# A change to a kernel

A Trainium2 kernel in raw Bass for eight cores. Each change is traced through the code before it is run; then its result is given, and at the end why.

## The inputs

From the reference program:

~~~python
D_MODEL = 2048
BATCH = 4
SEQ = 2048
DEPTH = 1
SSM_WIDTH = D_MODEL // 2
SSM_GROUP = 16
SSM_GROUPS = SSM_WIDTH // SSM_GROUP
SSM_STATE = 64
DT_MIN = 0.001
DT_MAX = 0.1
POOL_WIDTH = D_MODEL // 2
POOL_WINDOWS = (2, 4, 8, 16)
POOL_GROUP = POOL_WIDTH // len(POOL_WINDOWS)
N_BRANCH = 2
IN_WIDTH = SSM_WIDTH + POOL_WIDTH + N_BRANCH * D_MODEL
D_FF = 4 * D_MODEL
N_MOD = 6
LN_EPS = 1e-5
ALPHA = (2.0 * DEPTH) ** 0.25
BETA = (8.0 * DEPTH) ** -0.25
def setup_inputs(seed: int = 0) -> dict:
    key = jax.random.key(seed)
    ks = jax.random.split(key, 26)
    f32 = jnp.float32
    L = DEPTH
    def nrm(k, shape, scale):
        return jax.random.normal(k, shape, f32) * scale
    n_idx = jnp.arange(SSM_STATE, dtype=f32)
    return {
        'x': nrm(ks[0], (BATCH, SEQ, D_MODEL), 1.0),
        'c': nrm(ks[1], (BATCH, D_MODEL), 1.0),
        'w_ada': nrm(ks[2], (L, D_MODEL, N_MOD * D_MODEL), 0.5 * D_MODEL ** -0.5),
        'b_ada': nrm(ks[3], (L, N_MOD * D_MODEL), 0.02),
        'w_in': nrm(ks[4], (L, D_MODEL, IN_WIDTH), D_MODEL ** -0.5),
        'lam_re': -0.5 + nrm(ks[5], (L, SSM_GROUPS, SSM_STATE), 0.01),
        'lam_im': math.pi * n_idx + nrm(ks[6], (L, SSM_GROUPS, SSM_STATE), 0.01),
        'log_dt': jax.random.uniform(ks[7], (L, SSM_GROUPS), f32,
                                     math.log(DT_MIN), math.log(DT_MAX)),
        'ssm_b_re': nrm(ks[8], (L, SSM_GROUPS, SSM_STATE, SSM_GROUP), (2.0 * SSM_GROUP) ** -0.5),
        'ssm_b_im': nrm(ks[9], (L, SSM_GROUPS, SSM_STATE, SSM_GROUP), (2.0 * SSM_GROUP) ** -0.5),
        'ssm_c_re': nrm(ks[10], (L, SSM_GROUPS, SSM_GROUP, SSM_STATE), (2.0 * SSM_STATE) ** -0.5),
        'ssm_c_im': nrm(ks[11], (L, SSM_GROUPS, SSM_GROUP, SSM_STATE), (2.0 * SSM_STATE) ** -0.5),
        'ssm_d': nrm(ks[12], (L, SSM_WIDTH), 1.0),
        'w_glu_val': nrm(ks[13], (L, SSM_WIDTH, D_MODEL), BETA * SSM_WIDTH ** -0.5),
        'w_glu_gate': nrm(ks[14], (L, SSM_WIDTH, D_MODEL), SSM_WIDTH ** -0.5),
        'w_pool': nrm(ks[15], (L, len(POOL_WINDOWS), POOL_GROUP, POOL_GROUP), POOL_GROUP ** -0.5),
        'pool_scale': 1.0 + nrm(ks[16], (L, POOL_WIDTH), 0.1),
        'w_pool_out': nrm(ks[17], (L, POOL_WIDTH, D_MODEL), BETA * POOL_WIDTH ** -0.5),
        'w_out': nrm(ks[18], (L, D_MODEL, D_MODEL), BETA * D_MODEL ** -0.5),
        'ln1_g': 1.0 + nrm(ks[19], (L, D_MODEL), 0.02),
        'ln1_b': nrm(ks[20], (L, D_MODEL), 0.02),
        'w_ff1': nrm(ks[21], (L, D_MODEL, D_FF), D_MODEL ** -0.5),
        'w_ff2': nrm(ks[22], (L, D_FF, D_MODEL), BETA * D_FF ** -0.5),
        'ln2_g': 1.0 + nrm(ks[23], (L, D_MODEL), 0.02),
        'ln2_b': nrm(ks[24], (L, D_MODEL), 0.02),
    }
~~~

## The kernel

This version passes the check below. Parts that the changes do not touch are left out, as marked.

~~~python
import numpy as np
from contextlib import ExitStack
import concourse.bass as bass
import concourse.mybir as mybir
from concourse.bass_utils import run_bass_kernel_spmd
F32 = mybir.dt.float32
BF16 = mybir.dt.bfloat16
I32 = mybir.dt.int32
ALU = mybir.AluOpType
AF = mybir.ActivationFunctionType
AX = mybir.AxisListType
D = 2048
T = 1024
DFF = 8192
KB = 1024
ALPHA = float(2.0 ** 0.25)
EPS = 1e-5
TWO_PI = float(2.0 * np.pi)
SIN_SCALE = TWO_PI * 0.9999995
# ... lines 20 to 30 stand in the diff
        return [(f, half) for f in range(8) for half in range(2)] + rest
    if qd:
        return [(f, half) for f in range(16) for half in range(2)]
    head = [(f, 0) for f in range(8)] + [(f, 1) for f in range(8)]
    return head + [(f, half) for f in range(8, 16) for half in range(2)]
def last_ff2_order():
    return [(nb, j) for j in (0, 1) for nb in range(3)] + [(3, 0), (3, 1)] + [(nb, j) for j in range(2, 8) for nb in range(4)]
def ff2_order(qd):
    return last_ff2_order() if qd == 3 else [(nb, j) for nb in range(4) for j in range(8)]
class Psum:
    def __init__(self):
        self.at = {}
        self.uses = [0] * 8
        self.turn = 0
        self.skip = None
    def claim(self, *key):
        b = self.turn
        if b == self.skip:
            b = (b + 1) % 8
        self.turn = (b + 1) % 8
        self.at[key] = (b, self.uses[b])
        self.uses[b] += 1
def psum_plan():
# ... lines 54 to 82 left out
        if j:
            for n2 in range(2):
                p.claim("uo", j - 1, n2)
    for b in range(8):
        p.claim("ugo", b)
        p.claim("so", b, 0)
        p.claim("so", b, 1)
        for g2 in range(2):
            p.claim("xc", b, g2)
            p.claim("tu", b, g2)
        for name in s5_ada(b):
            p.claim(*name)
        p.claim("z", b)
    for k8 in range(8):
# ... lines 97 to 117 stand in the diff
    for nb in range(4):
        for j in range(4, 8):
            p.claim("wo", nb, j)
            if j == 6:
                for q in range(4):
                    p.claim("tr2", nb, q)
    for qd in range(4):
        for n, (f, half) in enumerate(ff1_order(qd)):
            p.claim("f1", qd, f, half)
            if qd == 0 and n in (0, 2, 4, 6):
                for q in range(4):
                    p.claim("tr2", 4 + n // 2, q)
        for nb, j in ff2_order(qd):
            p.claim("f2", qd, nb, j)
    return p.at
def weight_plan():
    order = [(("ada", i), i % 2) for i in range(8)] + [(("wu", 0), 0), (("wu", 1), 1)]
    order += [(name, n % 2) for n, name in enumerate(S5_ADA + [("wq", 0), ("wq", 1)])]
# ... lines 136 to 142 stand in the diff
    ring = [(kind, qd, k) for qd in (1, 2, 3) for kind in ("f1", "f2") for k in range(4)]
    ring.remove(("f2", 3, 1))
    order += [(name, (2, 0, 1)[n % 3]) for n, name in enumerate(ring)]
    order.insert(-2, (("f2", 3, 1), 4))
    got, reach, holder = {}, [0] * 5, [None] * 5
    holder[3] = ("gb", 3)
    holder[4] = ("f1 first half",)
    for name, b in order:
        reach[b] += 32 if name[0] == "glu" else 16
        got[name] = (b, reach[b], holder[b])
        holder[b] = name
    return got
def last_group(name):
    kind = name[0]
    if kind == "ada":
        return ("ada",)
    if kind in ("adac", "g1", "g2"):
# ... lines 160 to 164 left out
    if kind == "wpool":
        return ("pw", 7, 1)
    if kind == "glu":
        return ("gate", name[1], 7)
    if kind in ("ga", "po", "gb"):
# ... lines 170 to 177 left out
def wsrc(w, r0, nrows, c0, ncols):
    return w[r0:r0 + nrows, c0:c0 + ncols].rearrange("(kc p) n -> p kc n", p=128)
def build():
    nc = bass.Bass("TRN2", target_bir_lowering=False)
    def din(name, shape, dt=F32):
        return nc.dram_tensor(name, list(shape), dt, kind="ExternalInput").ap()
    x_own = din("x_own", [T, D])
    x_prev = din("x_prev", [T, D])
    c_row = din("c_row", [D])
    flag_d = din("flag", [128, 1])
    w_ada = din("w_ada", [D, 6 * D])
    b_ada = din("b_ada", [1, 6 * D])
    w_in = din("w_in", [D, 6144])
# ... lines 191 to 198 left out
    w_val = din("w_glu_val", [1024, D])
    w_gate = din("w_glu_gate", [1024, D])
    w_pool = din("w_pool", [1024, 256])
    pool_scale = din("pool_scale", [1024])
    w_pool_out = din("w_pool_out", [1024, D])
    w_out = din("w_out", [D, D])
    ln1_g = din("ln1_g", [1, D])
    ln1_b = din("ln1_b", [1, D])
    w_ff1 = din("w_ff1", [D, DFF])
    w_ff2 = din("w_ff2", [DFF, D])
    ln2_g = din("ln2_g", [1, D])
    ln2_b = din("ln2_b", [1, D])
# ... lines 211 to 215 left out
    out_d = nc.dram_tensor("out", [T, D], F32, kind="ExternalOutput").ap()
# ... lines 217 to 219 left out
    with es:
        def sb(shape, dtype, name):
            return es.enter_context(nc.sbuf_tensor("s_" + name, list(shape), dtype))
# ... lines 223 to 236 left out
        pscale = sb([128, 8], F32, "pscale")
# ... lines 238 to 250 left out
        bank_free = [sem("bank_free%d" % i) for i in range(8)]
# ... lines 252 to 286 left out
        pooled_rdy = sem("pooled_rdy")
# ... lines 288 to 302 left out
        BIG, RB = 64 * KB, 152 * KB
        def carve(base, off, n, dt):
            return at_kb(base + off, n, dt)
        def fb(b):
            return bank[b][:]
# ... lines 308 to 351 left out
        class ScanTiles:
            def __init__(self, region, base):
# ... lines 354 to 361 left out
                self.zt = carve(region, base + 20608, 2048, BF16).rearrange("p (j q g2 h) -> p j q g2 h", j=8, q=4, g2=2)
# ... lines 363 to 372 left out
        qsT = carve(BIG, 16 * KB, 16 * KB, BF16).rearrange("p (k n) -> p k n", k=8)
# ... lines 374 to 377 left out
        mg1 = [at_kb((186 + 2 * i) * KB, 2 * KB, F32) for i in range(4)]
        mg2 = [at_kb(o * KB, 2 * KB, F32) for o in (164, 166, 184, 194)]
# ... lines 380 to 391 left out
        def full(e, *key):
            b, n = at[key]
            e.wait_ge(bank_full[b], n + 1)
            return b
        def evicted(e, *keys):
            most = {}
            for key in keys:
                b, n = at[key]
                most[b] = max(most.get(b, 0), n + 1)
            for b in sorted(most):
                e.wait_ge(bank_free[b], most[b])
# ... lines 403 to 408 left out
        def pe_program(t):
            def claim(*key):
                b, n = at[key]
                if n:
                    t.wait_ge(bank_free[b], n)
                return b
            def group(key, n, lhs, rhs, cols=512):
                b = claim(*key)
                for kc in range(n):
                    i = t.matmul(fb(b)[:, 0:cols], lhsT=lhs(kc), rhs=rhs(kc), start=(kc == 0), stop=(kc == n - 1))
                i.then_inc(bank_full[b], 1)
            def weights(*name):
                i, reach, _ = wat[name]
                t.wait_ge(w_ld[i], reach)
                return wb[i]
            def tr32(b, col0, in_ap, npart):
                return t.transpose(out=fb(b)[:, col0:col0 + npart], in_=in_ap, identity=identf[0:npart, 0:npart])
            def ada_columns(*name):
                w = weights(*name)
                b = claim(*name)
                for m in range(4):
                    for kc in range(16):
                        i = t.matmul(fb(b)[:, m:m + 1], lhsT=w[:, kc, m * 128:(m + 1) * 128], rhs=crep[:, kc, 0:1], start=(kc == 0), stop=(kc == 15))
                i.then_inc(bank_full[b], 1)
            def ada_row(*name):
                w = weights(*name)
                group(name, 16, lambda kc: crep[:, kc, :], lambda kc: w[:, kc, :])
# ... lines 436 to 464 left out
            def matrices_in():
                t.wait_ge(mats_rdy, 1)
                for r in range(2):
                    for g8 in range(4):
                        b = claim("minT", r, g8)
                        for gi in range(8):
                            i = t.transpose(out=bb(b)[:, gi * 128:(gi + 1) * 128], in_=Rm[r][:, g8 * 8 + gi, :], identity=identb[:])
                        i.then_inc(bank_full[b], 1)
            def toeplitz(g4):
                pr = slice(64 * (g4 % 2), 64 * (g4 % 2) + 64)
                b = claim("toep", g4)
                for gi in range(4):
                    gq = (g4 // 2) * 4 + gi
                    cols = slice(gi * 128, (gi + 1) * 128)
                    t.matmul(fb(b)[:, cols], lhsT=Rm[0][pr, gq, :], rhs=Cre[pr, gq, :], start=True, stop=False)
                    i = t.matmul(fb(b)[:, cols], lhsT=Rm[1][pr, gq, :], rhs=Cimn[pr, gq, :], start=False, stop=True)
                i.then_inc(bank_full[b], 1)
            for n in range(8):
                w = weights("ada", n).rearrange("p a b -> p (a b)").rearrange("p (k n) -> p k n", k=4)
                for m in range(16):
                    for kc in range(4):
                        i = t.matmul(fb(ab)[:, 16 * n + m:16 * n + m + 1], lhsT=w[:, kc, m * 128:(m + 1) * 128],
# ... lines 487 to 503 left out
            def u_rows(kind, j, h, w):
                for n2 in range(2):
                    group((kind, j, n2), 16, lambda kc: h[:, kc, :], lambda kc: w[n2][:, kc, :])
            def scan_in(kind, b8, U, tm):
# ... lines 508 to 510 left out
                for gi in range(8):
                    i = t.transpose(out=bb(b)[:, gi * 128:(gi + 1) * 128], in_=U[:, 8 * b8 + gi].rearrange("p i h -> p (i h)"), identity=identb[:])
                i.then_inc(bank_full[b], 1)
                evicted(t, ("ug" + kind, b8))
                for ri in range(2):
                    b = claim("s" + kind, b8, ri)
                    for gi in range(4):
                        for g2 in range(2):
                            rows = slice(64 * g2, 64 * g2 + 64)
                            i = t.matmul(fb(b)[rows, gi * 128:(gi + 1) * 128], lhsT=MinT[:, 4 * b8 + gi, ri, rows], rhs=tm.ug[:, 2 * gi + g2, :], start=True, stop=True)
                    i.then_inc(bank_full[b], 1)
            wu = [weights("wu", 0), weights("wu", 1)]
# ... lines 523 to 540 left out
            stage_end(t, 2, pe_end)
            for b8 in range(8):
                scan_in("o", b8, Uown, to)
                for g2 in range(2):
                    pr = slice(64 * g2, 64 * g2 + 64)
                    b = claim("xc", b8, g2)
                    t.wait_ge(x_rdy, b8 + 1)
                    for gi in range(4):
                        cols = slice(gi * 128, (gi + 1) * 128)
                        t.matmul(fb(b)[:, cols], lhsT=to.xre[pr, gi, :], rhs=Cre[pr, 4 * b8 + gi, :], start=True, stop=False)
                        i = t.matmul(fb(b)[:, cols], lhsT=to.xim[pr, gi, :], rhs=Cimn[pr, 4 * b8 + gi, :], start=False, stop=True)
                    i.then_inc(bank_full[b], 1)
                    b = claim("tu", b8, g2)
                    for gi in range(4):
# ... lines 555 to 564 stand in the diff
                    i = t.transpose(out=bb(b)[:, j * 128:(j + 1) * 128], in_=to.zt[:, j].rearrange("p q g h -> p (q g h)"), identity=identb[:])
                i.then_inc(bank_full[b], 1)
            stage_end(t, 3, pe_end)
            for k8 in range(8):
                w = weights("wq", k8 // 4)
                ms = slice((k8 % 4) * 128, (k8 % 4 + 1) * 128)
                for half in range(2):
                    group(("uq", k8, half), 16, lambda kc: w[:, kc, ms], lambda kc: HT[:, kc, half * 512:(half + 1) * 512])
# ... lines 573 to 585 stand in the diff
                    evicted(t, ("z", 7))
                for i in range(8):
# ... lines 588 to 597 stand in the diff
                for i in range(8):
                    m, hs = i // 2, slice((i % 2) * 512, (i % 2 + 1) * 512)
                    group(("po", mb, i), 8, lambda kc: w[:, kc, m * 128:(m + 1) * 128], lambda kc: qsT[:, kc, hs])
                w = weights("gb", mb)
# ... lines 602 to 609 stand in the diff
                for m in range(16):
                    if nb == 0 and j == 0 and m % 12 == 0:
                        t.wait_ge(merged_rdy, 24 if m == 0 else 32)
                    i = t.matmul(fb(b), lhsT=merged[:, j, m, :], rhs=w[:, m, :], start=(m == 0), stop=(m == 15))
                i.then_inc(bank_full[b], 1)
            def norm_transposes(j):
                t.wait_ge(norm_rdy, j + 1)
                transposes("tr2", j, nb2[j % 2], 4)
            for nb in range(4):
                for j in range(4):
                    w_out_group(nb, j)
            for nb in range(4):
                for j in range(4, 8):
                    w_out_group(nb, j)
                    if j == 6:
                        norm_transposes(nb)
            for qd in range(4):
                for n, (f, half) in enumerate(ff1_order(qd)):
                    w = weights("f1", qd, f // 4)
# ... lines 629 to 631 left out
                    group(("f1", qd, f, half), 16, lambda kc: w[:, kc, fs], lambda kc: h2T[:, 4 * half:4 * half + 4, kc, :])
                    if qd == 0 and n in (0, 2, 4, 6):
                        norm_transposes(4 + n // 2)
                for n, (nb, j) in enumerate(ff2_order(qd)):
                    w = weights("f2", qd, nb)
                    b = claim("f2", qd, nb, j)
                    for f in range(16):
                        if n == 0 and f in (0, 12):
                            t.wait_ge(act_rdy, 32 * qd + (24 if f == 0 else 32))
                        i = t.matmul(fb(b), lhsT=aT[:, f, j * 128:(j + 1) * 128], rhs=w[:, f, :], start=(f == 0), stop=(f == 15))
                    i.then_inc(bank_full[b], 1)
        def act_program(s):
# ... lines 644 to 650 left out
            small(bcA[2][0:32, :], sc_re.rearrange("(gq g2) o p -> gq (g2 o p)", g2=2), bc_ld[2])
            small(bcA[3][0:32, :], sc_im.rearrange("(gq g2) o p -> gq (g2 o p)", g2=2), bc_ld[3])
# ... lines 653 to 656 left out
            small(bst[0:32, :], b_ada[0, 0:2 * D].rearrange("(r p) -> r p", p=128), vec_ld)
            small(bst[32:64, :], b_ada[0, 3 * D:5 * D].rearrange("(r p) -> r p", p=128), vec_ld)
            b = full(s, "c")
            s.activation(out=cact, in_=fb(b)[:, 0:16], func=AF.Silu).then_inc(bank_free[b], 1)
# ... lines 661 to 666 left out
            trig(1, 1, out=m8[:], in_=a_t, func=AF.Exp, scale=8.0)
            trig(2, 2, out=magn, in_=kdec, func=AF.Exp, scale=-1.0)
            trig(3, 2, out=mag, in_=kdec, func=AF.Exp)
            trig(4, 3, out=LTs, in_=msin, func=AF.Sin, scale=-SIN_SCALE)
            trig(5, 4, out=LTc, in_=mcos, func=AF.Sin, scale=-SIN_SCALE, bias=HALF_PI)
            trig(6, 5, out=TS, in_=whole, func=AF.Sin, scale=-SIN_SCALE)
            trig(7, 6, out=TC, in_=TC, func=AF.Sin, scale=-SIN_SCALE, bias=HALF_PI)
            for r in range(2):
                for g8 in range(4):
                    b = full(s, "minT", r, g8)
                    s.activation(out=MinT[:, g8 * 8:(g8 + 1) * 8, r, :], in_=bb(b).rearrange("p (g m) -> p g m", g=8), func=AF.Copy).then_inc(bank_free[b], 1)
            def deviation(k):
                j = k % 8
                s.wait_ge(var_rdy, k + 1)
                s.activation(out=sdv[:, j:j + 1], in_=mv[:, j, 1:2], func=AF.Sqrt, bias=EPS).then_inc(std_rdy, 1)
            def evict_transposes(kind, j, dst, scale, bias):
                for q in (0, 2):
                    b = full(s, kind, j, q)
                    for kk in range(4):
                        kc = 4 * q + kk
                        i = s.activation(out=dst(kc), in_=bb(b)[:, kk * 128:(kk + 1) * 128], func=AF.Identity, scale=scale[:, kc:kc + 1], bias=bias[:, kc:kc + 1])
                    i.then_inc(bank_free[b], 1)
            def modulated(kind, j, dst):
                b = full(s, kind, j, 0)
                for kc in range(8):
                    i = s.activation(out=dst(kc), in_=bb(b)[:, kc * 128:(kc + 1) * 128], func=AF.Identity, scale=sc1p[:, kc:kc + 1], bias=modA[:, 0, kc:kc + 1])
                i.then_inc(bank_free[b], 1)
            def normal(k, kind):
# ... lines 695 to 698 left out
                s.activation(out=nbf[j % 2], in_=xt[k % 3], func=AF.Identity, scale=rstd[:, j:j + 1], bias=nmr[:, j:j + 1]).then_inc(nbf_rdy, 1)
            def evict_u(kind, j, U):
                b = full(s, kind, j, 0)
                s.activation(out=U[:, 0:32, j, :], in_=fb(b).rearrange("p (g h) -> p g h", g=32), func=AF.Copy).then_inc(bank_free[b], 1)
            def evict_ug(kind, b8, tm):
# ... lines 704 to 708 left out
                s.activation(out=tm.ug.rearrange("p g c -> p (g c)"), in_=bb(b), func=AF.Copy).then_inc(bank_free[b], 1)
# ... lines 710 to 744 left out
            for b8 in range(8):
                evict_ug("o", b8, to)
                for g2 in range(2):
                    q = 2 * b8 + g2
                    b = full(s, "tu", b8, g2)
                    s.wait_ge(x_rdy, b8 + 1)
                    if q:
                        s.wait_ge(z_rdy, q)
                    s.activation(out=tmpC, in_=fb(b), func=AF.Copy).then_inc(bank_free[b], 1)
                    evicted(s, ("xc", b8, g2))
                    s.activation(out=sqb, in_=to.ysb, func=AF.Square).then_inc(sq_rdy, 1)
                    s.wait_ge(garg_rdy, q + 1)
                    s.activation(out=to.sg, in_=sqb, func=AF.Sigmoid, scale=GELU_C).then_inc(gsig_rdy, 1)
                b = full(s, "z", b8)
                s.activation(out=zT[:, b8, :], in_=bb(b), func=AF.Copy).then_inc(bank_free[b], 1)
            stage_end(s, 3, act_end)
            for k8 in range(8):
# ... lines 762 to 771 stand in the diff
            for mb in range(4):
                for i in range(8):
                    if i >= 2:
                        evicted(s, ("val", mb, i - 2))
                    elif mb:
                        s.wait_ge(merged_rdy, 8 * (mb - 1) + 7 + i)
                    sigmoid(i, "gate", mb, i)
                for i in range(8):
                    if i >= 2:
                        s.wait_ge(ga_used, 8 * mb + i - 1)
                    else:
                        evicted(s, ("val", mb, 6 + i))
                    sigmoid(i, "ga", mb, i)
                if mb:
                    s.wait_ge(merged_rdy, 8 * mb)
                for i in range(8):
                    b = full(s, "po", mb, i)
                    s.activation(out=tmpB[:, i // 2, (i % 2) * 512:(i % 2 + 1) * 512], in_=fb(b), func=AF.Copy).then_inc(bank_free[b], 1)
                for i in range(8):
# ... lines 791 to 794 left out
                    sigmoid(i, "gb", mb, i)
            def normalise(j):
# ... lines 797 to 800 left out
                s.activation(out=nb2[j % 2], in_=xres[:, j, :], func=AF.Identity, scale=rstd[:, j:j + 1], bias=nmr[:, j:j + 1]).then_inc(norm_rdy, 1)
# ... lines 802 to 808 left out
            for qd in range(4):
                for i, (f, half) in enumerate(ff1_order(qd)):
# ... lines 811 to 814 left out
                    s.activation(out=rl[n % 2], in_=fb(b), func=AF.Relu).then_inc(bank_free[b], 1)
# ... lines 816 to 820 left out
            for j in range(8):
                deviation(24 + j)
                s.wait_ge(fshift_rdy, j + 1)
                s.activation(out=xres[:, j, :], in_=xres[:, j, :], func=AF.Identity, scale=rstd[:, j:j + 1], bias=nmr[:, j:j + 1]).then_inc(fact_rdy, 1)
        def dve_program(v):
# ... lines 826 to 831 left out
            def ada_columns_add(row, k, *name):
                b = full(v, *name)
                i = v.tensor_tensor(out=modA[:, row, 4 * k:4 * k + 4], in0=fb(b)[:, 0:4], in1=bcol[:, row, 4 * k:4 * k + 4], op=ALU.add)
                i.then_inc(bank_free[b], 1)
            def ada_row_add(n, dst, *name):
                b = full(v, *name)
                v.wait_ge(bada_ld[n % 2], 16 * (n // 2 + 1))
                v.tensor_tensor(out=dst, in0=fb(b), in1=bada[n % 2][:], op=ALU.add).then_inc(bank_free[b], 1)
# ... lines 840 to 851 left out
            v.tensor_copy(out=lll, in_=fb(b)[:, 0:96]).then_inc(bank_free[b], 1)
# ... lines 853 to 871 left out
            for n, dst in enumerate((bre, bim, Cq_re, Cq_im)):
                b = full(v, "perm", n)
                v.tensor_copy(out=dst, in_=fb(b).rearrange("p (h g) -> p g h", h=16)).then_inc(bank_free[b], 1)
            b = full(v, "vec")
            v.tensor_copy(out=lnA[:].rearrange("p a b -> p (a b)"), in_=fb(b)[:, 16:48])
            v.tensor_copy(out=pscale[:], in_=fb(b)[:, 48:56])
            v.tensor_copy(out=bcol[:].rearrange("p a b -> p (a b)"), in_=fb(b)[:, 128:192])
            v.tensor_copy(out=dvec[:], in_=fb(b)[:, 64:128]).then_inc(bank_free[b], 1)
# ... lines 880 to 927 left out
            def triangle(g4):
                b = full(v, "toep", g4)
                tg = Tsb.rearrange("p (q two) n -> p q two n", two=2)[:, (g4 // 2) * 4:(g4 // 2) * 4 + 4, g4 % 2, :]
                v.tensor_tensor(out=tg, in0=fb(b).rearrange("p (a b) -> p a b", a=4), in1=maskT[:].unsqueeze(1).broadcast_to([128, 4, 128]), op=ALU.mult).then_inc(bank_free[b], 1)
# ... lines 932 to 934 left out
            step(v.tensor_reduce(out=modA[:, 0:2, :], in_=fb(b)[:, 0:128].rearrange("p (r q m) -> p r m q", r=2, q=4), axis=AX.X, op=ALU.add))
            settled()
            v.tensor_tensor(out=modA[:, 0:2, :], in0=modA[:, 0:2, :], in1=bcol[:, 0:2, :], op=ALU.add).then_inc(bank_free[b], 1)
# ... lines 938 to 966 left out
            def modulated(kind, j, dst):
# ... lines 968 to 970 left out
                i.then_inc(bank_free[b], 1)
            def evict_transposes(kind, j, dst, scale, bias):
                for q in (1, 3):
                    b = full(v, kind, j, q)
                    for kk in range(4):
                        kc = 4 * q + kk
                        i = v.tensor_scalar(out=dst(kc), in0=bb(b)[:, kk * 128:(kk + 1) * 128], scalar1=scale[:, kc:kc + 1], scalar2=bias[:, kc:kc + 1], op0=ALU.mult, op1=ALU.add)
                    i.then_inc(bank_free[b], 1)
            def evict_u(kind, j, U):
                b = full(v, kind, j, 1)
                v.tensor_copy(out=U[:, 32:64, j, :], in_=fb(b).rearrange("p (g h) -> p g h", g=32)).then_inc(bank_free[b], 1)
            def scan(kind, b8, tm):
                gqs = slice(4 * b8, 4 * b8 + 4)
                b_re, b_im = at["s" + kind, b8, 0][0], at["s" + kind, b8, 1][0]
                s_re = fb(b_re).rearrange("p (g c) -> p g c", g=4)
                s_im = fb(b_im).rearrange("p (g c) -> p g c", g=4)
# ... lines 987 to 995 left out
                v.tensor_tensor(out=tm.t1, in0=s_im, in1=tcd, op=ALU.mult).then_inc(bank_free[b_im], 1)
                v.tensor_tensor(out=tm.t2, in0=s_re, in1=tsd, op=ALU.mult).then_inc(bank_free[b_re], 1)
# ... lines 998 to 1006 left out
                for gi in range(4):
                    for w_, v_ in ((tm.wre, tm.vre), (tm.wim, tm.vim)):
                        m8c = m8[:, 4 * b8 + gi:4 * b8 + gi + 1].broadcast_to([128, 128])
                        if kind == "p":
                            step(v.tensor_tensor_scan(out=w_[:, gi, 1:129], data0=m8c, data1=v_[:, gi, :], initial=w_[:, gi, 0:1], op0=ALU.mult, op1=ALU.add))
                        else:
                            step(v.tensor_tensor_scan(out=w_[:, gi, 1:129], data0=v_[:, gi, :], data1=m8c, initial=w_[:, gi, 0:1], op0=ALU.add, op1=ALU.mult))
# ... lines 1014 to 1081 left out
            for b8 in range(8):
                scan("o", b8, to)
                for g2 in range(2):
                    q = 2 * b8 + g2
                    b = full(v, "xc", b8, g2)
                    evicted(v, ("tu", b8, g2))
                    v.tensor_tensor(out=to.ysb, in0=fb(b), in1=tmpC, op=ALU.add).then_inc(bank_free[b], 1)
                    v.wait_ge(sq_rdy, q + 1)
                    step(v.tensor_scalar(out=sqb, in0=sqb, scalar1=0.044715, scalar2=1.0, op0=ALU.mult, op1=ALU.add))
                    settled()
                    v.tensor_tensor(out=sqb, in0=sqb, in1=to.ysb, op=ALU.mult).then_inc(garg_rdy, 1)
                    if g2 == 0 and b8:
                        evicted(v, ("z", b8 - 1))
                    v.wait_ge(gsig_rdy, q + 1)
                    v.tensor_tensor(out=to.zt[:, :, :, g2, :].rearrange("p j q h -> p q j h"), in0=to.sg.rearrange("p (q j h) -> p q j h", q=4, j=8),
# ... lines 1097 to 1115 stand in the diff
                    pads = (pA, pB)
                    settled()
                    for lvl, s_ in enumerate((1, 2, 4, 8)[:gi + 1]):
                        dst = pads[lvl % 2]
                        if s_ < 8:
                            step(v.tensor_tensor(out=dst[:, s_:8, :], in0=cur[:, s_:8, :], in1=cur[:, 0:8 - s_, :], op=ALU.add))
                            step(v.tensor_tensor(out=dst[:, 0:s_, 1:130], in0=cur[:, 0:s_, 1:130], in1=cur[:, 8 - s_:8, 0:129], op=ALU.add))
                        else:
                            step(v.tensor_tensor(out=dst[:, :, 1:130], in0=cur[:, :, 1:130], in1=cur[:, :, 0:129], op=ALU.add))
                        settled()
                        cur = dst
                    oth = pads[(gi + 1) % 2]
                    v.wait_ge(rct_ld, 16 * (gi + 1))
                    step(v.tensor_tensor(out=oth[:, :, 2:130], in0=cur[:, :, 2:130], in1=rct, op=ALU.mult))
# ... lines 1130 to 1144 stand in the diff
                    evicted(v, ("gb", mb, i), ("po", mb, i))
                    step(v.tensor_tensor(out=gate[i % 2], in0=gate[i % 2], in1=cell(tmpB, i), op=ALU.mult))
# ... lines 1147 to 1154 stand in the diff
            settled()
            step(v.tensor_tensor(out=B2[:], in0=B2[:], in1=modA[:, 2, :], op=ALU.add))
            settled()
            v.tensor_tensor(out=G2[:], in0=G2[:], in1=lnA[:, 0, :], op=ALU.mult).then_inc(g2b2_rdy, 1)
            v.wait_ge(g2b2_rdy, 1)
            def residual_add(n, nb, j):
                ns = slice(nb * 512, (nb + 1) * 512)
                if nb == 0:
                    v.wait_ge(xres_ld[j], 16)
                b = full(v, "wo", nb, j)
                v.tensor_tensor(out=tq[n % 4], in0=fb(b), in1=mg1[nb], op=ALU.mult).then_inc(bank_free[b], 1)
                evicted(v, ("wo", nb, j))
                step(v.scalar_tensor_tensor(out=xres[:, j, ns], in0=xres[:, j, ns], scalar=ALPHA, in1=tq[n % 4], op0=ALU.mult, op1=ALU.add))
            def norm_part(j):
# ... lines 1169 to 1192 left out
            def mlp_add(n, qd, nb, j):
                ns = slice(nb * 512, (nb + 1) * 512)
                b = full(v, "f2", qd, nb, j)
                v.tensor_tensor(out=tf[n % 4], in0=fb(b), in1=mg2[nb], op=ALU.mult).then_inc(bank_free[b], 1)
# ... lines 1197 to 1239 left out
        def pool_program(g):
            def load(name, *parts):
                i, _, before = wat[name]
                if before == ("ada", 6):
                    g.wait_ge(ada_read, 7)
                elif before is not None:
                    full(g, *last_group(before))
                for dst, src in parts:
                    g.dma_start(out=wb[i][:, dst, :] if not isinstance(dst, tuple) else wb[i][:, dst[0], dst[1]], in_=src).then_inc(w_ld[i], 16)
            every = slice(0, 16)
            low, high = slice(0, 8), slice(8, 16)
            for n in range(8):
                k, _, _ = wat["ada", n]
                if n >= 2:
                    g.wait_ge(ada_read, n - 1)
                g.dma_start(out=wb[k].rearrange("p a b -> p (a b)").rearrange("p (k n) -> p k n", k=4),
# ... lines 1256 to 1264 stand in the diff
            def glu_load(mb):
                load(("glu", mb), (low, wsrc(w_val, 0, 1024, mb * 512, 512)), (high, wsrc(w_gate, 0, 1024, mb * 512, 512)))
            glu_load(0)
            load(("wpool",), ((low, slice(0, 256)), w_pool.rearrange("(r p) n -> p r n", p=128)))
            for mb in range(4):
# ... lines 1270 to 1280 stand in the diff
                if qd == 1:
                    g.wait_ge(res_rdy, 8)
                for fb4 in range(4):
                    load(("f1", qd, fb4), (every, wsrc(w_ff1, 0, D, qd * 2048 + fb4 * 512, 512)))
                for nb in range(4):
                    load(("f2", qd, nb), (every, wsrc(w_ff2, qd * 2048, 2048, nb * 512, 512)))
        def sp_program(y):
            def small(out, in_, sem_):
                y.dma_start(out=out, in_=in_, allow_slow_non_contiguous=True).then_inc(sem_, 16)
            small(identf[:], identf_d, c_ld)
            small(lamA[0][0:32, :], lam_re.rearrange("(gq g2) p -> gq (g2 p)", g2=2), lam_ld)
            small(lamA[1][0:32, :], lam_im.rearrange("(gq g2) p -> gq (g2 p)", g2=2), lam_ld)
            small(ld2[0:32, :], log_dt.rearrange("(gq g2) -> gq g2", g2=2), lam_ld)
            small(kvec, kvec_d, lam_ld)
            small(bcA[0][0:32, :], sb_re.rearrange("(gq g2) p h -> gq (g2 p h)", g2=2), bc_ld[0])
            small(bcA[1][0:32, :], sb_im.rearrange("(gq g2) p h -> gq (g2 p h)", g2=2), bc_ld[1])
            small(iota, iota_d, tab_ld)
            small(maskT[:], maskT_d, tab_ld)
            small(flag[:], flag_d, tab_ld)
            def bias(n, name, n0):
                if n >= 2:
                    evicted(y, (("g1", "g2")[(n - 2) // 4], (n - 2) % 4))
                y.dma_start(out=bada[n % 2][:], in_=b_ada[:, n0:n0 + 512].broadcast_to([128, 512])).then_inc(bada_ld[n % 2], 16)
            for k in range(16):
                if k == 2:
                    y.wait_ge(mats_rdy, 1)
# ... lines 1307 to 1313 stand in the diff
            for gi in range(4):
# ... lines 1315 to 1320 stand in the diff
                if j == 0:
                    full(y, "gate", 3, 7)
                if j == 2:
                    full(y, "po", 3, 7)
                if j == 4:
                    y.wait_ge(merged_rdy, 32)
                y.dma_start(out=xres[:, j, :], in_=xov[:, j, :]).then_inc(xres_ld[j], 16)
            full(y, "wo", 1, 7)
            y.dma_start(out=ln1[0], in_=ln1_g.broadcast_to([128, D])).then_inc(ln1_ld, 16)
            y.dma_start(out=ln1[1], in_=ln1_b.broadcast_to([128, D])).then_inc(ln1_ld, 16)
            full(y, "f1", 3, 15, 1)
            i, reach, _ = wat["f2", 3, 3]
            y.wait_ge(w_ld[i], reach)
            y.dma_start(out=ln2[0], in_=ln2_g.broadcast_to([128, D])).then_inc(ln2_ld, 16)
            y.dma_start(out=ln2[1], in_=ln2_b.broadcast_to([128, D])).then_inc(ln2_ld, 16)
# ... lines 1336 to 1366 left out
def make_in_maps(inputs, cores=range(8)):
    f = lambda a: np.ascontiguousarray(np.asarray(a, dtype=np.float32))
    x = f(inputs["x"])
    shared = dict(
        w_ada=f(inputs["w_ada"][0]), b_ada=f(inputs["b_ada"][0]).reshape(1, -1), w_in=f(inputs["w_in"][0]),
# ... lines 1372 to 1382 left out
    zeros = np.zeros((T, D), np.float32)
    maps = []
    for core in cores:
        b, half = core // 2, core % 2
# ... lines 1387 to 1394 left out
def kernel(**inputs):
    nc = build()
    maps = make_in_maps(inputs)
    res = run_bass_kernel_spmd(nc, maps, core_ids=list(range(8)))
    out = np.empty((4, 2 * T, D), np.float32)
    for core in range(8):
        b, half = core // 2, core % 2
        out[b, half * T:(half + 1) * T] = np.asarray(res.results[core]["out"], dtype=np.float32)
    return out
~~~

## The check

Each version is built for the chip and then run in the instruction-level simulator with its race detector on. The run must end, and the outputs must be finite and agree with the reference within bounds. A version can fail by a data race, a semaphore race, a deadlock, NaN or inf, wrong values, a read of memory that it has not written, or a refusal by the build. The simulator fills memory that was never written with NaN and refuses most reads of bytes that still belong to an earlier tile. The race detector takes semaphore waits and drains, with what follows from them, as order. Queue order serves between TensorE's matmuls and transposes, except in the row-tile case below; on another engine it does not order a compute instruction's write after an earlier compute instruction's read, whatever the distance. It also counts as data races, when nothing orders them, two engines on one PSUM bank and 32-partition quadrant, reads included; two matmuls from different row tiles of one tiling mode into one bank and quadrant; and two Pool instructions in which different Q7 cores both read or both write the same 16 partitions, the cores being counted from each operand's start partition. A wait on an engine's compute instruction covers its earlier compute instructions. Most reads of SBUF or PSUM bytes last written under another tensor's name are refused, padding included.

## Change 1, to the kernel above

~~~diff
--- before.py
+++ after.py
@@ -20,11 +20,13 @@
 GELU_C = 1.5957691216057308
 HALF_PI = float(np.pi / 2)
 ROUND = float(1.5 * 2 ** 23)
-S5_ADA = [("adac", k) for k in range(8)] + [("g1", k) for k in range(4)]
-G2_AT = ((0,), (1, 2), (3,), ())
+S5_ADA = [("adac", k) for k in range(6)]
+MERGE_ADA = (((("adac", 6),), (("adac", 7),), (("g1", 0),)), ((("g1", 1),), (("g1", 2),), (("g1", 3),)),
+             ((("g2", 0),), (("g2", 1),), (("g2", 2),)), ((("g2", 3),), (), ()))
 def s5_ada(b8):
-    n = (3 * b8) // 2
-    return S5_ADA[n:(3 * b8 + 3) // 2]
+    return S5_ADA[b8:b8 + 1]
+def pooled_at(k8):
+    return {5: (0, 1), 6: (2, 3), 7: (4, 5, 6, 7)}.get(k8, ())
 def ff1_order(qd):
     if qd == 3:
         rest = [(f, 0) for f in range(8, 16)] + [(f, 1) for f in range(8, 16)]
@@ -97,21 +99,25 @@
         for half in range(2):
             p.claim("uq", k8, half)
         p.claim("ut", k8)
-    for k8 in range(8):
-        for half in range(2):
-            p.claim("pw", k8, half)
+        for k in pooled_at(k8):
+            for half in range(2):
+                p.claim("pw", k, half)
     for mb in range(4):
         for i in range(8):
             p.claim("val", mb, i)
             p.claim("gate", mb, i)
+        for name in MERGE_ADA[mb][0]:
+            p.claim(*name)
         for i in range(8):
             p.claim("ga", mb, i)
+        for name in MERGE_ADA[mb][1]:
+            p.claim(*name)
         for i in range(8):
             p.claim("po", mb, i)
         for i in range(8):
             p.claim("gb", mb, i)
-        for k in G2_AT[mb]:
-            p.claim("g2", k)
+        for name in MERGE_ADA[mb][2]:
+            p.claim(*name)
     for nb in range(4):
         for j in range(4):
             p.claim("wo", nb, j)
@@ -136,7 +142,8 @@
     order += [(("glu", 0), 2), (("wpool",), 0)]
     ring = []
     for mb in range(4):
-        ring += [("glu", mb), ("ga", mb), ("po", mb), ("gb", mb)] + [("g2", k) for k in G2_AT[mb]]
+        for name, more in ((("glu", mb), MERGE_ADA[mb][0]), (("ga", mb), MERGE_ADA[mb][1]), (("po", mb), ()), (("gb", mb), MERGE_ADA[mb][2])):
+            ring += [name] + list(more)
     order += [(name, (1, 0, 2)[n % 3]) for n, name in enumerate(ring[1:])]
     order += [(("wo", 0), 0), (("wo", 1), 2), (("wo", 2), 1), (("wo", 3), 3)]
     order += [((kind, 0, k), k % 2) for kind in ("f1", "f2") for k in range(4)]
@@ -555,10 +562,7 @@
                         i = t.matmul(fb(b)[:, gi * 128:(gi + 1) * 128], lhsT=to.ug[:, 2 * gi + g2, :], rhs=Tsb[:, 8 * b8 + 2 * gi + g2, :], start=True, stop=True)
                     i.then_inc(bank_full[b], 1)
                 for name in s5_ada(b8):
-                    if name[0] == "adac":
-                        ada_columns(*name)
-                    else:
-                        ada_row(*name)
+                    ada_columns(*name)
                 b = claim("z", b8)
                 t.wait_ge(z_rdy, 2 * b8 + 2)
                 for j in range(8):
@@ -573,13 +577,19 @@
                 if k8 == 0:
                     t.wait_ge(tail_rdy, 8)
                 group(("ut", k8), 16, lambda kc: w[:, kc, ms], lambda kc: tail[:, kc, :], cols=16)
-            w = weights("wpool")
-            for gi in range(4):
-                t.wait_ge(pooled_rdy, 2 * gi + 2)
-                for a in range(2):
+                for k in pooled_at(k8):
+                    wp = weights("wpool")
+                    gi, a = k // 2, k % 2
+                    t.wait_ge(pooled_rdy, 2 * gi + 2)
                     for half in range(2):
-                        group(("pw", 2 * gi + a, half), 2, lambda bs: w[:, 2 * gi + bs, a * 128:(a + 1) * 128],
+                        group(("pw", k, half), 2, lambda bs: wp[:, 2 * gi + bs, a * 128:(a + 1) * 128],
                               lambda bs: pooledT[:, 2 * gi + bs, half * 512:(half + 1) * 512])
+            def modulation(names):
+                for name in names:
+                    if name[0] == "adac":
+                        ada_columns(*name)
+                    else:
+                        ada_row(*name)
             for mb in range(4):
                 w = weights("glu", mb)
                 if mb == 0:
@@ -588,10 +598,12 @@
                     m, hs = i // 2, slice((i % 2) * 512, (i % 2 + 1) * 512)
                     group(("val", mb, i), 8, lambda kc: w[:, kc, m * 128:(m + 1) * 128], lambda kc: zT[:, kc, hs])
                     group(("gate", mb, i), 8, lambda kc: w[:, 8 + kc, m * 128:(m + 1) * 128], lambda kc: zT[:, kc, hs])
+                modulation(MERGE_ADA[mb][0])
                 w = weights("ga", mb)
                 for i in range(8):
                     m, hs = i // 2, slice((i % 2) * 512, (i % 2 + 1) * 512)
                     group(("ga", mb, i), 16, lambda kc: w[:, kc, m * 128:(m + 1) * 128], lambda kc: HT[:, kc, hs])
+                modulation(MERGE_ADA[mb][1])
                 w = weights("po", mb)
                 if mb == 0:
                     evicted(t, *[("pw", k8, half) for k8 in range(8) for half in range(2)])
@@ -602,8 +614,7 @@
                 for i in range(8):
                     m, hs = i // 2, slice((i % 2) * 512, (i % 2 + 1) * 512)
                     group(("gb", mb, i), 16, lambda kc: w[:, kc, m * 128:(m + 1) * 128], lambda kc: HT[:, kc, hs])
-                for k in G2_AT[mb]:
-                    ada_row("g2", k)
+                modulation(MERGE_ADA[mb][2])
             def w_out_group(nb, j):
                 w = weights("wo", nb)
                 b = claim("wo", nb, j)
@@ -762,10 +773,10 @@
                 for half in range(2):
                     b = full(s, "uq", k8, half)
                     s.activation(out=upT[:, k8, 4 * half:4 * half + 4, 2:130], in_=fb(b).rearrange("p (j c) -> p j c", j=4), func=AF.Copy).then_inc(bank_free[b], 1)
-            for k8 in range(8):
-                for half in range(2):
-                    b = full(s, "pw", k8, half)
-                    s.activation(out=qsT[:, k8, half * 512:(half + 1) * 512], in_=fb(b), func=AF.Identity, scale=pscale[:, k8:k8 + 1]).then_inc(bank_free[b], 1)
+                for k in pooled_at(k8):
+                    for half in range(2):
+                        b = full(s, "pw", k, half)
+                        s.activation(out=qsT[:, k, half * 512:(half + 1) * 512], in_=fb(b), func=AF.Identity, scale=pscale[:, k:k + 1]).then_inc(bank_free[b], 1)
             def sigmoid(i, *key):
                 b = full(s, *key)
                 s.activation(out=gate[i % 2], in_=fb(b), func=AF.Sigmoid).then_inc(bank_free[b], 1)
@@ -1097,19 +1108,17 @@
                                     in1=to.ysb.rearrange("p (q j h) -> p q j h", q=4, j=8), op=ALU.mult).then_inc(z_rdy, 1)
                     v.wait_ge(z_rdy, q + 1)
                 for name in s5_ada(b8):
-                    if name[0] == "adac":
-                        ada_columns_add(2 + name[1] // 4, name[1] % 4, *name)
-                    else:
-                        ada_row_add(name[1], mg1[name[1]], *name)
+                    ada_columns_add(2 + name[1] // 4, name[1] % 4, *name)
             stage_end(v, 3, dve_end)
             step(v.memset(pA, 0.0))
             step(v.memset(pB, 0.0))
-            for k8 in range(8):
+            def history(k8):
                 b = full(v, "ut", k8)
                 v.tensor_scalar(out=upT[:, k8, :, 0:2], in0=fb(b)[:, 0:16].rearrange("p (j c) -> p j c", j=8), scalar1=flag[:, 0:1], scalar2=None, op0=ALU.mult).then_inc(bank_free[b], 1)
             for gi in range(4):
                 for a in range(2):
                     k8 = 2 * gi + a
+                    history(k8)
                     u_ = upT[:, k8]
                     cur = u_
                     evicted(v, ("uq", k8, 0), ("uq", k8, 1), ("ut", k8))
@@ -1130,15 +1139,26 @@
                     settled()
                     v.tensor_tensor(out=pooledT[:, k8, :].rearrange("p (j c) -> p j c", j=8), in0=oth[:, :, 2:130], in1=u_[:, :, 2:130], op=ALU.subtract).then_inc(pooled_rdy, 1)
                     v.wait_ge(pooled_rdy, k8 + 1)
+            def modulation(names):
+                for name in names:
+                    k = name[1]
+                    if name[0] == "adac":
+                        ada_columns_add(2 + k // 4, k % 4, *name)
+                    elif name[0] == "g1":
+                        ada_row_add(k, mg1[k], *name)
+                    else:
+                        ada_row_add(4 + k, mg2[k], *name)
             for mb in range(4):
                 cell = lambda tile, i: tile[:, i // 2, (i % 2) * 512:(i % 2 + 1) * 512]
                 for i in range(8):
                     b = full(v, "val", mb, i)
                     evicted(v, ("gate", mb, i))
                     v.tensor_tensor(out=cell(tmpA, i), in0=fb(b), in1=gate[i % 2], op=ALU.mult).then_inc(bank_free[b], 1)
+                modulation(MERGE_ADA[mb][0])
                 for i in range(8):
                     evicted(v, ("ga", mb, i), ("val", mb, i))
                     v.tensor_tensor(out=cell(tmpA, i), in0=cell(tmpA, i), in1=gate[i % 2], op=ALU.mult).then_inc(ga_used, 1)
+                modulation(MERGE_ADA[mb][1])
                 v.wait_ge(ga_used, 8 * mb + 8)
                 for i in range(8):
                     half = slice(4 * (i % 2), 4 * (i % 2) + 4)
@@ -1147,8 +1167,7 @@
                     settled()
                     v.tensor_tensor(out=merged[:, half, 4 * mb + i // 2, :], in0=gate[i % 2].rearrange("p (j c) -> p j c", j=4),
                                     in1=cell(tmpA, i).rearrange("p (j c) -> p j c", j=4), op=ALU.add).then_inc(merged_rdy, 1)
-                for k in G2_AT[mb]:
-                    ada_row_add(4 + k, mg2[k], "g2", k)
+                modulation(MERGE_ADA[mb][2])
             step(v.tensor_scalar(out=G2[:], in0=modA[:, 3, :], scalar1=1.0, scalar2=None, op0=ALU.add))
             settled()
             step(v.tensor_tensor(out=B2[:], in0=lnA[:, 1, :], in1=G2[:], op=ALU.mult))
@@ -1256,9 +1275,11 @@
                             in_=wsrc(w_ada, n % 4 * 512, 512, n // 4 * D, D)).then_inc(w_ld[k], 16)
             for n2 in range(2):
                 load(("wu", n2), (every, wsrc(w_in, 0, D, n2 * 512, 512)))
-            for name in S5_ADA:
-                row, k = (3 + name[1] // 4, name[1] % 4) if name[0] == "adac" else (2, name[1])
-                load(name, (every, wsrc(w_ada, 0, D, row * D + k * 512, 512)))
+            def modulation(names):
+                for name in names:
+                    row = {"adac": 3 + name[1] // 4, "g1": 2, "g2": 5}[name[0]]
+                    load(name, (every, wsrc(w_ada, 0, D, row * D + name[1] % 4 * 512, 512)))
+            modulation(S5_ADA)
             for mb in range(2):
                 load(("wq", mb), (every, wsrc(w_in, 0, D, 1024 + mb * 512, 512)))
             g.wait_ge(x_rdy, 8)
@@ -1270,11 +1291,12 @@
                 c0 = mb * 512
                 if mb:
                     glu_load(mb)
+                modulation(MERGE_ADA[mb][0])
                 load(("ga", mb), (every, wsrc(w_in, 0, D, 2048 + c0, 512)))
+                modulation(MERGE_ADA[mb][1])
                 load(("po", mb), (low, wsrc(w_pool_out, 0, 1024, c0, 512)))
                 load(("gb", mb), (every, wsrc(w_in, 0, D, 4096 + c0, 512)))
-                for k in G2_AT[mb]:
-                    load(("g2", k), (every, wsrc(w_ada, 0, D, 5 * D + k * 512, 512)))
+                modulation(MERGE_ADA[mb][2])
             for nb in range(4):
                 load(("wo", nb), (every, wsrc(w_out, 0, D, nb * 512, 512)))
             for qd in range(4):
@@ -1307,7 +1329,7 @@
                 if k >= 3:
                     y.wait_ge(nbf_rdy, k - 2)
                 y.dma_start(out=xt[k % 3], in_=(xpv if k < 8 else xov)[:, k % 8, :]).then_inc(xt_ld[k % 3], 16)
-            for k in range(4):
+            for k in range(2):
                 bias(k, ("g1", k), 2 * D + k * 512)
             stage_end(y, 2, None)
             stage_end(y, 3, None)
@@ -1315,6 +1337,8 @@
                 if gi:
                     y.wait_ge(pooled_rdy, 2 * gi)
                 y.dma_start(out=rct, in_=rc_d[gi:gi + 1, :].rearrange("o (j c) -> o j c", j=8).broadcast_to([128, 8, 128])).then_inc(rct_ld, 16)
+            for k in range(2, 4):
+                bias(k, ("g1", k), 2 * D + k * 512)
             for k in range(4):
                 bias(4 + k, ("g2", k), 5 * D + k * 512)
             for j in range(8):
~~~

### Trace

1. The diff in order.
 - `S5_ADA` shrinks to adac 0-5; `MERGE_ADA` spreads adac 6-7, g1 0-3 and g2 0-3 over three places per `mb`; `pooled_at` is new.
 - `psum_plan`: the pw claims move inside the `k8` loop, and the modulation claims follow gate, ga and gb.
 - `weight_plan`: the ring grows by six names.
 - PE: S5 issues columns only, pw runs at k8 = 5, 6, 7, and `modulation` is new.
 - ACT: pw evictions move into the `k8` loop.
 - DVE: `history(k8)` moves into the pooling loop; `modulation` writes modA, mg1 and mg2.
 - Pool: the load order changes.
 - SP: bias 0-1 stay early, bias 2-3 follow the rct loads.

2. Does `MERGE_ADA` have the nesting its readers assume? `(((("adac", 6),), ...` opens the whole, mb 0, slot 0 and the name, so `MERGE_ADA[0][0]` is a tuple holding one name, and `MERGE_ADA[3]` is `((("g2", 3),), (), ())`. All ten names appear once, and `claim(*name)` gets ("adac", 6).

3. PSUM claim order against PE issue order. S5: xc/tu twice, then ada, then z in both. Pooling: uq 0, uq 1, ut, then for each k two pw in both. Merge: val/gate, slot 0, ga, slot 1, po, gb, slot 2 in both. Each `at` count is therefore met in the order that `claim` expects.

4. Weight slots. S5_ADA plus wq is eight names on slots n%2: adac0→0 ... adac5→1, wq0→0, wq1→1; wpool→0 has holder wq0, as before. `ring[1:]` over (1, 0, 2): adac6→1 (holder wq1), ga0→0 (wpool), adac7→2 (glu0), po0→1 (adac6), gb0→0 (ga0), g1 0→2 (adac7), glu1→1 (po0). Middle: ga2→1 (g1 3), g2 1→0 (glu2). End: g2 3→1 (gb2), ga3→0, po3→2, gb3→1 at n = 24. Formerly gb3 stood at n = 18; both are 0 mod 3, so wo0→0, wo1→2 and wo2→1 meet the same kinds of holder as before.
 Pool loads in that order: `glu_load`, slot 0, ga, slot 1, po, gb, slot 2. Each load into a slot that already has a holder here waits on `full(g, *last_group(before))`, a group that PE issues earlier than the consumer, so no load waits on its own consumer.

5. Can the wpool release fail? ga0 waits for ("pw", 7, 1), still the last pw that PE issues (k8 = 7, k = 7, half = 1). `wp` is a separate name, so `w` for wq is not replaced inside the iteration, and the lambdas run at once.

6. Deadlock in the pooling loop, counting claims from uq 0 as 0: uq,uq,ut take 3k to 3k+2 up to k8 = 5; pw 0-1 take 18-21; k8 = 6 takes 22-24, pw 2-3 take 25-28; k8 = 7 takes 29-31, pw 4-7 take 32-39.
 - A ut bank is freed by `history`, now behind the pooling of earlier k8. ut 1 (claim 5) is reused at 13 (uq 4,1): history(1) needs pooling of 0, hence uq 0 and ut 0, both issued, and the first rct load.
 - ut 3 (11) is reused at 19 (pw 0,1): history(3) needs pooling 0-2, with uq 2 evicted by ACT before it blocks on pw, and rct 1, which SP issues at pooled_rdy 2.
 - ut 6 (24) is reused at 32: history(6) needs pooling 5.
 - ut 7 (31) is reused at 39 (pw 7,1): history(7) needs pooling 6, hence uq 6, which ACT evicted at k8 = 6.
 pw 0 waits pooled_rdy 2, while ACT has evicted uq 0-5 before asking for pw 0. pw 6 waits 8, which needs uq 7; ACT evicts it before pw 4. No wait points forward.

7. `history` itself: it writes `upT[:, k8, :, 0:2]` and increments bank_free; the first pooling read comes after `evicted(v, ..., ("ut", k8))`, which covers that write. Each `pooledT` result is waited on by `v.wait_ge(pooled_rdy, k8 + 1)` before the pads are reused.

8. Does early pooling overwrite anything still read? Formerly pooledT was first written after all eight ut groups, and qsT after them too. Now `pooledT[:, 0]` and `qsT[:, 0]` are written while PE still reads HT, wq1 and `tail`. HT is read in ga and gb together with the po reads of qsT, so qsT does not overlap it, and pooledT formerly coexisted with HT still needed later. Slot 1 received ga or po weights beside qsT, and ring loads into the slots could run while pooledT was being filled. `tail` has its allocation in left-out lines; no printed line places it over pooledT or qsT, so this point remains open and no fault can be shown from it.

9. PE reads of pooledT: `t.wait_ge(pooled_rdy, 2 * gi + 2)` covers both bs = 2gi and 2gi+1. The po matmuls wait `evicted(t, *[("pw", ...)])` over all sixteen, so qsT is complete.

10. The bias ring. bada has two buffers. bias 0, 1 are loaded early; bias(2) waits eviction of g1 0 (mb 0, end), bias(3) g1 1, bias(4) g1 2, bias(5) g1 3, bias(6) g2 0, bias(7) g2 1 (mb 2). DVE waits `bada_ld[n % 2]` at 16*(n//2+1): g1 2 at 32 on buffer 0, g2 3 (n = 7) at 64 on buffer 1. Does SP get stuck ahead of rct? No: the rct loop precedes bias(2). The xres loads after bias(7) first wait for ("gate", 3, 7), which comes later than g2 1 anyway. Each reload follows the DVE read through bank_free.

11. The merge chain. DVE order is val, slot 0, ga, slot 1, gb/po, slot 2, which agrees with PE. With adac6 after gate, PE's ga 0-6 claims wait on banks that DVE's val loop and ACT's gate sigmoids free, and ga 7 on the bank of adac6, which DVE's `ada_columns_add` frees. ACT's first two gates of the next block need merged_rdy 8*(mb-1)+7+i, incremented before slot 2, so the late row add does not hold them. The gb sigmoid waits (791 to 794) are left out; their code is unchanged and the new DVE work adds no dependency of ACT on a later PE group.

12. New late writes. adac 6-7 write `modA[:, 3, 8:16]`; G2 reads row 3 after mb 3, with many `settled()` and merged-phase waits on later DVE instructions between, and a wait covers earlier instructions of that engine. mg1 0-3 are written by mb 1 and mg2 3 at mb 3 slot 0, long before residual_add and mlp_add. Their bytes already had to stay theirs from earlier moments, so later writing exposes no other owner. crep was already read in the merge by g2, and `bcol[:]` is used as an allocated tensor.

13. Operands: `ada_columns_add` reads one PSUM input and one SBUF input into SBUF, legal for VectorE; the Trainium skill's VectorE page says that a same-engine read after a write needs a semaphore, and steps 7 and 12 name those waits. The Pool DMA rows (3 + k//4, 2, 5) and columns (k%4*512) equal the old ones.

14. Weighing: no fault follows from printed lines. The riskiest new access is `history(k8)` and the early pw evictions against bank reuse; the counts in step 6, with ACT evicting uq before pw, close it. The unseen place of `tail` is the remaining risk, as a data race. The forecast is a pass.

Verdict before the run: it passes the check (chance of passing: 82 in 100).

### Result

The version passed the check. It also gave the right result on a Trainium2 chip.

## Why change 1 passed

A near version deadlocked:

~~~text
DeadlockException: Deadlock detected!
simulate(): machine quiescent with 5 timeline(s) still parked — deadlock:
  Core 0: ACT waits for PE, PE waits for ACT.
  Core 0: ACT is stuck at I-11596 (EventSemaphore, just before kernel.py:775): bank_full6 (Sem106) is 25 and must be >= 26. PE I-3183 (Matmult, kernel.py:425) would add 1, but comes 16 instructions after I-3167, where PE is stuck; 64 more instructions would add to it.
  Core 0: PE is stuck at I-3167 (EventSemaphore, just before kernel.py:425): bank_free6 (Sem114) is 24 and must be >= 25. ACT I-11597 (Activation, kernel.py:775) would add 1, but comes 1 instruction after I-11596, where ACT is stuck; 65 more instructions would add to it.
[cut]
~~~

From that version to this one:

~~~diff
--- before.py
+++ after.py
@@ -1330,5 +1330,5 @@
                     y.wait_ge(nbf_rdy, k - 2)
                 y.dma_start(out=xt[k % 3], in_=(xpv if k < 8 else xov)[:, k % 8, :]).then_inc(xt_ld[k % 3], 16)
-            for k in range(4):
+            for k in range(2):
                 bias(k, ("g1", k), 2 * D + k * 512)
             stage_end(y, 2, None)
@@ -1338,4 +1338,6 @@
                     y.wait_ge(pooled_rdy, 2 * gi)
                 y.dma_start(out=rct, in_=rc_d[gi:gi + 1, :].rearrange("o (j c) -> o j c", j=8).broadcast_to([128, 8, 128])).then_inc(rct_ld, 16)
+            for k in range(2, 4):
+                bias(k, ("g1", k), 2 * D + k * 512)
             for k in range(4):
                 bias(4 + k, ("g2", k), 5 * D + k * 512)
~~~

The easiest break is SP's order. `bias(2, ...)` begins with `evicted(y, ("g1", 0))`, and the change moves that group to the end of merge block 0. The `rct` loads stand later in SP's program, and DVE's pooling stops at `v.wait_ge(rct_ld, 16 * (gi + 1))`. The passing version issues only `range(2)` early and runs `for k in range(2, 4)` after the `rct` loop.

The near version kept `range(4)` early. SP then parks on g1 0, no `rct` arrives, and DVE halts at `k8` = 0, after `history(0)` and before `history(1)`. Counting from uq 0 as claim 0, ut 1 is claim 5, and its bank returns at claim 13, uq 4 half 1. PE cannot claim it.

The message agrees: `bank_free6` is 24 and 25 is needed; PE's releasing Matmult comes 16 instructions on, one group; ACT waits for that group at `bank_full6` 26. The ACT instruction it names would free use 26, so the missing release is likely DVE's for ut 1. The part of the message that is shown names neither SP nor DVE.

In the kernel before the change, the early loop was safe because g1 was evicted inside the S5 loop, ahead of pooling. The rule comes from the code: a wait holds everything later in its engine's program.

The trace in hindsight. The forecast was right. Step 10 decided it, with "the rct loop precedes bias(2)". Step 6 supplies the link, since "ut 1 (claim 5) is reused at 13 (uq 4,1)" needs `history(1)` and so the first rct load; the near run stops in a way that fits that count. Step 8 left the place of `tail` open because its allocation is not printed; the pass settles that for the checker. Step 11 rested on left-out gb waits, and step 12 rested on the unprinted place of `crep`, which g2 3 now reads in merge block 3 and formerly read at the end of block 2. The plan's `skip` is also unseen, so the true bank numbers cannot be recounted, and the distances of eight claims in step 6 hold only while no bank is skipped. The message fits eight: 530 claims run from uq 0 to the last f2, and every eighth from claim 13 makes that group and 64 more.

To carry over. When a producer group moves to a later phase, list every engine that waits for its eviction, DMA issuers included, and check that nothing the earlier phase needs stands behind that wait in the same engine's program.
